# A change to a kernel

A Trainium2 kernel in Tile. Each change is traced through the code before it is run; then its result is given, and at the end why.

## The inputs

From the reference program:

~~~python
D_MODEL = 1024
BATCH = 1
SEQ = 512
DEPTH = 2
GRID_W = 64
CTX_LEN = 256
EPS = 1e-6
N_MOD = 6
ATTN_HEADS = 8
ATTN_KV_HEADS = 2
HEAD_DIM = 64
AXIS_DIM = HEAD_DIM // 2
ROPE_THETA = 10000.0
Q_BLOCK = 128
SSM_HEADS = 8
SSM_HEAD_DIM = 64
SSM_D_INNER = SSM_HEADS * SSM_HEAD_DIM
SSM_GROUPS = 2
SSM_STATE = 64
SSM_CONV_W = 3
SSM_CHUNK = 128
SSM_CONV_DIM = SSM_D_INNER + 2 * SSM_GROUPS * SSM_STATE
Q_DIM = ATTN_HEADS * HEAD_DIM
KV_DIM = ATTN_KV_HEADS * HEAD_DIM
IDX_K = Q_DIM
IDX_V = IDX_K + KV_DIM
IDX_Z = IDX_V + KV_DIM
IDX_XBC = IDX_Z + SSM_D_INNER
IDX_DT = IDX_XBC + SSM_CONV_DIM
IN_PROJ_DIM = IDX_DT + 2 * SSM_HEADS
MIX_OUT_DIM = Q_DIM + SSM_D_INNER
SC_CONV_W = 3
FFN_HIDDEN = -(-(8 * D_MODEL) // (3 * 256)) * 256
N_EVEN = (DEPTH + 1) // 2
N_ODD = DEPTH // 2
kernel_name = "hybrid_gqa_ssd_shortconv_dit_block"
~~~

The reference program's inputs, by name, type and shape:

~~~text
x: float32 [1, 512, 1024]
c: float32 [1, 1024]
ctx: float32 [1, 256, 1024]
c_ctx: float32 [1024]
ada_w: float32 [2, 1024, 6144]
ada_b: float32 [2, 6144]
norm_mix: float32 [2, 1024]
norm_ffn: float32 [2, 1024]
ffn_w_gate: float32 [2, 1024, 2816]
ffn_w_up: float32 [2, 1024, 2816]
ffn_w_down: float32 [2, 2816, 1024]
hy_w_in: float32 [1, 1024, 2064]
hy_q_norm: float32 [1, 64]
hy_k_norm: float32 [1, 64]
hy_conv_w: float32 [1, 3, 768]
hy_conv_b: float32 [1, 768]
hy_dt_bias: float32 [1, 2, 8]
hy_a_log: float32 [1, 2, 8]
hy_d_skip: float32 [1, 8]
hy_ssm_norm: float32 [1, 512]
hy_w_out: float32 [1, 1024, 1024]
sc_w_in: float32 [1, 1024, 3072]
sc_conv_w: float32 [1, 3, 1024]
sc_w_out: float32 [1, 1024, 1024]
final_norm: float32 [1024]
~~~

## The kernel

This version passes the check below. Parts that the changes do not touch are left out, as marked.

~~~python
from contextlib import ExitStack
import numpy as np
import concourse.bass as bass
from concourse import mybir
F32 = mybir.dt.float32
F32R = mybir.dt.float32r
I32 = mybir.dt.int32
AF = mybir.ActivationFunctionType
ALU = mybir.AluOpType
AX = mybir.AxisListType
PSUM = bass.MemoryType.PSUM
P = 128
D = 1024
KC = D // P
T = 512
# ... lines 16 to 23 stand in the diff
                  ("conv_w", 18), ("conv_b", 6), ("d_skip", 4), ("ssm_norm", 4), ("sc_conv", 24)):
    VEC[_name] = (_at, _n)
    _at += _n
# ... lines 27 to 34 stand in the diff
        self.tiles = [pool.tile([P, n // TC, nk, TC], F32R, name=f"{name}_{x}") for x in ("hi", "lo")]
    def at(self, k, e=None):
        return [a[:, :, k, :] if e is None else a[:, e, k, :] for a in self.tiles]
    def tok(self, k, c):
        return [a[:, c // 2, k, (c % 2) * P:(c % 2) * P + P] for a in self.tiles]
def halves(ap):
    return ap.rearrange("p (a b) -> p a b", a=2)
class Block:
    def __init__(self, ctx, tc, t):
# ... lines 44 to 47 left out
        for q in range(4):
            self.plan.append((t["w_kvd"][:, 2 * q:2 * q + 2, :], 544))
        for q in range(4):
            self.plan.append((t["w_q"][:, 2 * q:2 * q + 2, :], 1024))
        for j in range(10):
            self.plan.append((t["w_f"][j], 1024))
# ... lines 54 to 61 left out
    def pool(self, name, bufs=1, **kw):
        return self.ctx.enter_context(self.tc.tile_pool(name=name, bufs=bufs, **kw))
    def pump(self, n, queue=None):
        queue = self.queue if queue is None else queue
        while n > 0 and queue:
            try:
                next(queue[0])
                n -= 1
            except StopIteration:
                queue.pop(0)
    def split(self, hi, lo, src):
        nc = self.nc
        nc.scalar.copy(hi, src)
        nc.vector.tensor_tensor(lo, src, hi.bitcast(F32), ALU.subtract)
# ... lines 76 to 97 left out
    def tick(self, cols):
        while self.due:
# ... lines 100 to 104 left out
            wait = next(job, None)
            if wait is None:
                self.due.pop(0)
# ... lines 108 to 112 left out
    def rsqrt(self, pool, v, n):
# ... lines 114 to 118 left out
        nc.vector.tensor_scalar(y.bitcast(I32), h.bitcast(I32), -1, 0x5F3759DF, ALU.mult, ALU.add)
        nc.vector.tensor_scalar(h, v, -0.5, None, ALU.mult)
        for _ in range(3):
            nc.vector.tensor_tensor(t, y, y, ALU.mult)
            nc.vector.tensor_tensor(t, t, h, ALU.mult)
            nc.vector.scalar_tensor_tensor(y, t, 1.5, y, ALU.add, ALU.mult)
        return y
    def vec(self, name, i=0, n=None):
        at, m = VEC[name]
        return self.vecs[:, at + i:at + i + (m - i if n is None else n)]
    def row(self, name):
        at, m = ROW[name]
        return self.rows[:, at:at + m]
    def con(self, name, n=128):
        return self.cons[:, CON[name]:CON[name] + n]
    def setup(self):
        nc, t = self.nc, self.t
        self.cp = self.pool("const")
        self.wp = self.pool("weights")
        self.act = Pair(self.pool("hidden"), "act", KC)
        self.ps = self.pool("ps", space=PSUM)
        cp = self.cp
        self.vecs = cp.tile([P, NVEC], F32, name="vecs")
        self.rows = cp.tile([P, NROW], F32, name="rows")
        self.cons = cp.tile([P, NCON], F32, name="cons")
        nc.scalar.dma_start(out=self.vecs, in_=t["vecs"])
# ... lines 145 to 154 stand in the diff
        nc.scalar.activation(th, cc, AF.Tanh, scale=0.5)
        nc.vector.tensor_scalar(th, th, 1.0, 0.5, ALU.add, ALU.mult)
        nc.vector.tensor_tensor(self.sc, th, cc, ALU.mult)
        self.mod = cp.tile([P, 2, 6, KC], F32, name="mod")
        self.cmod = cp.tile([P, 2, KC], F32, name="cmod")
        self.gsc = cp.tile([P, 2, 2, KC], F32, name="gsc")
        self.cgsc = cp.tile([P, KC], F32, name="cgsc")
    def psA(self, shape=(P, 512)):
        return self.ps.tile(list(shape), F32, name="psA", tag="A", bufs=3)
    def psV(self, shape=(P, 512)):
        return self.ps.tile(list(shape), F32, name="psV", tag="V", bufs=1)
    def psS(self):
        return self.ps.tile([P, 1024], F32, name="psS", tag="S", bufs=2)
    def ada_first(self, pool, jobs):
        nc, t = self.nc, self.t
        for n, j in enumerate((0, 2, 1, 3)):
            part, half = j // 2, j % 2
            acc = self.psS()
            for q in range(4):
                w = pool.tile([P, 2, 512], F32, name="adaw", tag="adaw", bufs=8)
                nc.sync.dma_start(out=w, in_=t["ada"][0, j, :, 2 * q:2 * q + 2, :])
# ... lines 176 to 181 left out
            nc.scalar.copy(r2, acc[0:2, 0:512])
            cols = self.psA((P, 4, 2))
            for n in range(4):
                nc.tensor.matmul(cols[:, n, :], lhsT=r2[:, n * P:(n + 1) * P], rhs=self.ident[0:2, 0:2],
                                 start=True, stop=True)
            hs = slice(4 * half, 4 * half + 4)
            b = self.vec("ada_b", 4 * j, 4)
            nc.vector.tensor_tensor(self.mod[:, 0, part, hs], cols[:, :, 0], b, ALU.add)
            nc.vector.tensor_tensor(self.cmod[:, part, hs], cols[:, :, 1], b, ALU.add)
            if part == 1:
                g = self.vec("norm_mix", 4 * half, 4)
                nc.vector.scalar_tensor_tensor(self.gsc[:, 0, 0, hs], self.mod[:, 0, 1, hs], 1.0, g, ALU.add, ALU.mult)
                nc.vector.scalar_tensor_tensor(self.cgsc[:, hs], self.cmod[:, 1, hs], 1.0, g, ALU.add, ALU.mult)
                yield half
    def ada_rest(self, pool, layer, parts, acc=None, bufs=2):
        nc, t = self.nc, self.t
        for part in parts:
            for j in range(2):
# ... lines 200 to 214 left out
                ps = self.psA((P, 4))
                for n in range(4):
                    nc.tensor.matmul(ps[:, n:n + 1], lhsT=a[:, n * P:(n + 1) * P], rhs=self.con("ones", 1),
                                     start=True, stop=True)
# ... lines 219 to 231 left out
        per = xt.shape[1] // groups
# ... lines 233 to 264 left out
    def square(self, xt, d, e):
# ... lines 266 to 276 left out
        nc.gpsimd.tensor_tensor(self.acc[:, ts], self.acc[:, ts], sq, ALU.add)
    def renorm(self, terms, use):
        nc = self.nc
        yield 3500
        ss = self.psA((P, 2))
        for i in range(2):
            for x in terms:
                nc.tensor.matmul(ss[:, i:i + 1], lhsT=x[:, i * P:(i + 1) * P], rhs=self.con("ones", 1),
                                 start=(x is terms[0]), stop=(x is terms[1]))
        r = self.chain(self.np, ss, 2, 1.0 / D, EPS)
        yield 8500
        use(self.bcast(r, 2)[0])
    def hybrid(self):
# ... lines 290 to 294 left out
        with tc.tile_pool(name="start", bufs=1) as sp:
            ct = sp.tile([P, KC, TC], F32, name="ctxT")
            xt = sp.tile([P, KC, T], F32, name="xT0")
# ... lines 298 to 300 left out
            def scale(a, n):
                rb = sp.tile([P, n], F32, name="rb", tag=f"rb{n}")
                nc.scalar.copy(rb, self.rstd(sp, a, n))
                for k in range(KC):
                    nc.gpsimd.tensor_tensor(a[:, k], a[:, k], rb, ALU.mult)
            def first():
                load(ct, "ctxT")
                load(xt, "xT")
                scale(ct, TC)
            for half in self.ada_first(sp, [first, lambda: scale(xt, T)]):
                for k in range(4 * half, 4 * half + 4):
                    for a, g, s, o in ((ct, self.cgsc, self.cmod[:, 0], hc), (xt, self.gsc[:, 0, 0], self.mod[:, 0, 0], h)):
                        nc.vector.tensor_scalar(a[:, k], a[:, k], g[:, k:k + 1], s[:, k:k + 1], ALU.mult, ALU.add)
                        self.split(*o.at(k), halves(a[:, k]) if a is xt else a[:, None, k])
        with tc.tile_pool(name="mix", bufs=1) as mp:
            return self.mixer(mp, h, hc, hcp)
    def mixer(self, mp, h, hc, hcp):
# ... lines 318 to 324 stand in the diff
        scm = tc.tile_pool(name="ssm", bufs=1)
        sm = scm.__enter__()
        ppm = tc.tile_pool(name="proj", bufs=1, side="right")
        pp = ppm.__enter__()
        ada = [self.ada_rest(pp, 0, (2,), bufs=1)]
        kvl = [self.psA() for _ in range(3)] + [self.psV()]
        kvc = self.psS()
        kv = [kvc[:, 0:272], kvc[:, 512:784]] + [p[:, 0:272] for p in kvl]
        for q in range(4):
            w = self.take()
            wv = [a[:, :544].rearrange("p (a b) -> p a b", a=2) for a in w]
            for i in range(2):
                k = 2 * q + i
                for c in range(CHUNKS):
                    self.mm3(kv[c], hc.tok(k, c) if c < 2 else h.tok(k, c - 2), [wv[0][:, i], wv[1][:, i]], k == 0, k == KC - 1)
            self.pump(1, ada)
        ssk = pp.tile([P, CHUNKS, 2], F32, name="ssk")
        ssq = pp.tile([P, 4, 8], F32, name="ssq")
        kn = pp.tile([P, CHUNKS, 2, 64], F32, name="kn")
        qn = qd[:, :, :, 0, :]
        for c in range(CHUNKS):
            k3 = kv[c][:, 0:128].rearrange("p (a b) -> p a b", a=2)
            sq = pp.tile([P, 2, 64], F32, name="ksq", tag="ksq", bufs=2)
            nc.scalar.activation(sq, k3, AF.Square)
            nc.vector.tensor_reduce(ssk[:, c, :], sq, AX.X, ALU.add)
            nc.scalar.copy(kn[:, c], k3)
            nc.vector.tensor_copy(vz[:, c, :, 64:128], kv[c][:, 128:256].rearrange("p (a b) -> p a b", a=2))
            nc.vector.tensor_tensor(dt[:, c, :], kv[c][:, 256:272], self.row("dt_bias"), ALU.add)
        qs = [self.psS(), self.psS()]
        qp = [qs[i // 2][:, (i % 2) * 512:][:, :512] for i in range(4)]
        for q in range(4):
# ... lines 356 to 361 left out
            self.pump(1, ada)
        for c in range(4):
            q3 = qp[c].rearrange("p (a b) -> p a b", a=8)
            sq = pp.tile([P, T], F32, name="cs_a", tag="cs_a512", bufs=2).rearrange("p (a b) -> p a b", a=8)
            nc.scalar.activation(sq, q3, AF.Square)
            nc.vector.tensor_reduce(ssq[:, c, :], sq, AX.X, ALU.add)
            nc.scalar.copy(qn[:, c], q3)
        self.queue.append(self.heads_prep(mp, pp, ssk, ssq, kn, qn, kt, qd))
        xf = sm.tile([P, 4, T], F32, name="xf")
        zf = sm.tile([P, 4, T], F32, name="zf")
        bf = sm.tile([P, T], F32, name="bf")
        cf = sm.tile([P, T], F32, name="cf")
        xtok = sm.tile([P, CHUNKS, T], F32, name="xtok")
        btok = sm.tile([P, CHUNKS, 2, 2, 64], F32, name="btok")
        sd = {"xtok": xtok, "btok": btok, "hin": [sm.tile([P, 512], F32, name=f"hin{c}") for c in range(4)]}
        self.ssd_decay(mp, dt, sd)
        cw = sm.tile([P, 24], F32, name="half_conv")
        at = VEC["conv_w"][0]
        nc.vector.tensor_scalar(cw, self.vecs[:, at:at + 24], 0.5, None, ALU.mult)
# ... lines 381 to 387 stand in the diff
                self.mm3(pl, a, h.at(k), k == 0, k == KC - 1)
                if pc is not None:
                    self.mm3(pc, a, hc.at(k, 0), k == 0, k == KC - 1)
            if j < 6:
                dst = xf[:, j] if j < 4 else (bf if j == 4 else cf)
                self.conv_silu(pool, dst, pl, cw, j, T)
                self.to_tok(j, dst, 2, 4, xtok, btok)
                if pc is not None:
                    dc = pool.tile([P, TC], F32, name="ctx_f", tag="ctx_f", bufs=1)
                    self.conv_silu(pool, dc, pc, cw, j, TC)
                    self.to_tok(j, dc, 0, 2, xtok, btok)
            else:
# ... lines 400 to 406 stand in the diff
            self.pump(2)
            self.pump(1, ada)
        self.pump(1000)
        self.pump(1000, ada)
        ppm.__exit__(None, None, None)
        hcp.__exit__(None, None, None)
        m = self.act
        scm2 = tc.tile_pool(name="ssm2", bufs=1, reuse_waits="tile")
# ... lines 415 to 428 stand in the diff
        scm.__exit__(None, None, None)
        return m
    def heads_prep(self, mp, pp, ssk, ssq, kn, qn, kt, qd):
        nc = self.nc
        rk = self.head_rstd(pp, ssk.rearrange("p a b -> p (a b)"), 12)
        rq = self.head_rstd(pp, ssq.rearrange("p a b -> p (a b)"), 32)
        tabs = {}
        cos = self.con("cos").rearrange("p (a b) -> p a b", a=4)
        sin = self.con("sin").rearrange("p (a b) -> p a b", a=4)
        for nm in ("k_norm", "q_norm"):
            g = self.row(nm)
            tt = pp.tile([P, 4, 4, 32], F32, name=nm + "_tab")
            for i, (tb, o) in enumerate(((cos, 0), (sin, 32), (sin, 0), (cos, 32))):
                nc.gpsimd.tensor_tensor(tt[:, i], tb, g[:, None, o:o + 32].broadcast_to([P, 4, 32]), ALU.mult)
            tabs[nm] = tt
        yield
        for c in range(CHUNKS):
            kd = pp.tile([P, 2, 2, 64], F32, name="kd", tag="kd", bufs=1)
            kr = kn[:, c]
            nc.vector.tensor_tensor(kr, kr, rk[:, 2 * c:2 * c + 2, None].broadcast_to([P, 2, 64]), ALU.mult)
            if c < 2:
                g = self.row("k_norm")
                nc.vector.tensor_tensor(kd, kr[:, :, None, :].broadcast_to([P, 2, 2, 64]),
                                        g[:, None, None, :].broadcast_to([P, 2, 2, 64]), ALU.mult)
            else:
                self.rope(pp, kd, kr, tabs["k_norm"][:, :, c - 2, :], 2)
            tp = self.psA((P, 2, P))
            col = (512 + c * P) if c < 2 else (c - 2) * P
            for g in range(2):
                nc.tensor.transpose(out=tp[:, g, :], in_=kd[:, g].rearrange("p a b -> p (a b)"), identity=self.ident)
            for g in range(2):
                kk = kt[g][:, col:col + P]
                nc.scalar.copy(kk, tp[:, g, :])
                nc.vector.tensor_tensor(kk[64:128], tp[64:128, g, :], kk[64:128].bitcast(F32), ALU.subtract)
            if c % 2:
                yield
        for c in range(4):
            nc.vector.tensor_tensor(qn[:, c], qn[:, c], rq[:, 8 * c:8 * c + 8, None].broadcast_to([P, 8, 64]),
                                    ALU.mult)
            yield
            self.rope(pp, qd[:, c], qn[:, c], tabs["q_norm"][:, :, c, :], 8)
            yield
    def head_rstd(self, pool, ss, n):
        nc = self.nc
        v = pool.tile([P, n], F32, name=f"hr{n}")
        nc.vector.tensor_scalar(v, ss, 1.0 / 64, EPS, ALU.mult, ALU.add)
        return self.rsqrt(pool, v, n)
    def rope(self, pool, dst, src, tab, nh):
        nc = self.nc
        a, b = src[:, :, 0:32], src[:, :, 32:64]
        tb = [tab[:, i, None, :].broadcast_to([P, nh, 32]) for i in range(4)]
        uv = []
        for i, j in ((0, 1), (2, 3)):
# ... lines 482 to 485 left out
            uv.append((u, v))
        for (u, v), o, op in zip(uv, (0, 32), (ALU.subtract, ALU.add)):
            for e in range(2):
                (nc.vector, nc.gpsimd)[e].tensor_tensor(dst[:, :, e, o:o + 32], u, v, op)
    def conv_silu(self, pool, dst, ps, cw, j, n):
# ... lines 491 to 493 left out
        nc.scalar.activation(acc, ps, AF.Identity, bias=cw[:, 18 + j:19 + j], scale=cw[:, 6 + j:7 + j])
        nc.vector.scalar_tensor_tensor(acc[:, 1:n], ps[:, 0:n - 1], cw[:, j:j + 1], acc[:, 1:n], ALU.mult, ALU.add)
        nc.vector.scalar_tensor_tensor(acc[:, 0:n - 1], ps[:, 1:n], cw[:, 12 + j:13 + j], acc[:, 0:n - 1],
                                       ALU.mult, ALU.add)
        nc.scalar.activation(th, acc, AF.Tanh)
        nc.vector.scalar_tensor_tensor(dst, th, 1.0, acc, ALU.add, ALU.mult)
    def to_tok(self, j, src, c0, nc_, xtok, btok):
# ... lines 501 to 503 left out
        tp = self.psA((P, nc_, P))
        for c in range(nc_):
            nc.tensor.transpose(out=tp[:, c, :], in_=src[:, c * P:(c + 1) * P], identity=self.ident)
        if j < 4:
            nc.scalar.copy(xtok[:, c0:c0 + nc_, j * P:(j + 1) * P], tp)
        else:
            s = tp.rearrange("p c (g n) -> p c g n", g=2)
            for c in range(nc_):
                nc.scalar.copy(btok[:, c0 + c], s[:, c, :, None, :].broadcast_to([P, 2, 2, 64]))
    def ssd_decay(self, mp, dt, sd):
        nc, tc = self.nc, self.tc
        f96 = lambda n: mp.tile([P, CHUNKS, 16], F32, name=n)
        aneg = mp.tile([P, 16], F32, name="aneg")
        nc.scalar.activation(aneg, self.row("a_log"), AF.Exp)
        nc.vector.tensor_scalar(aneg, aneg, -1.0, None, ALU.mult)
        u, w, s, p = f96("sp_u"), f96("sp_w"), f96("sp_s"), f96("sp_p")
        nc.vector.scalar_tensor_tensor(u, dt, -1.0, dt, ALU.mult, ALU.min)
        nc.scalar.activation(u, u, AF.Exp)
        nc.vector.tensor_scalar(w, u, 2.0, None, ALU.add)
        nc.vector.reciprocal(w, w)
        nc.vector.tensor_tensor(w, w, u, ALU.mult)
        nc.vector.tensor_tensor(s, w, w, ALU.mult)
        nc.vector.tensor_scalar(p, s, 2.0 / 17, 2.0 / 15, ALU.mult, ALU.add)
        for i in range(6, -1, -1):
            nc.vector.tensor_tensor(p, p, s, ALU.mult)
# ... lines 529 to 559 stand in the diff
                    xw[:, e], sd["xtok"][:, c, g * 256:(g + 1) * 256].rearrange("p (a b) -> p a b", a=4),
                    sd["wd"][:, c, 8 * e + 4 * g:8 * e + 4 * g + 4, None].broadcast_to([P, 4, 64]), ALU.mult)
            lo, n = 256 * dirs[0], 256 * len(dirs)
            nc.tensor.matmul(st[:, lo:lo + n], lhsT=sd["btok"][:, c, g].rearrange("p a b -> p (a b)"),
                             rhs=xw.rearrange("p a b c -> p (a b c)")[:, lo:lo + n], start=True, stop=True)
            for e in dirs:
                r = slice(64 * e, 64 * e + 64)
                out.append((g, e, st[r, 256 * e:256 * e + 256]))
        return out
    def ssd_advance(self, sd, dst, src, st, c, e):
        nc = self.nc
        r = slice(64 * e, 64 * e + 64)
        for g, ee, ps in st:
            if ee != e:
                continue
            gs = slice(256 * g, 256 * g + 256)
            if src is None:
                nc.vector.tensor_copy(dst[r, gs], ps)
                continue
            nc.gpsimd.tensor_tensor(
                dst[r, gs].rearrange("p (a b) -> p a b", a=4), src[r, gs].rearrange("p (a b) -> p a b", a=4),
                sd["dec"][r, c, 8 * e + 4 * g:8 * e + 4 * g + 4, None].broadcast_to([64, 4, 64]), ALU.mult)
            nc.vector.tensor_tensor(dst[r, gs], dst[r, gs], ps, ALU.add)
    def ssd_context(self, pp, sd):
# ... lines 584 to 597 stand in the diff
        yield
    def ssd(self, mp, sm, m, dt, xf, zf, bf, cf, sd, feature):
        nc, tc = self.nc, self.tc
        hin, xtok = sd["hin"], sd["xtok"]
        cdup = [sm.tile([P, T], F32, name=f"cdup{g}") for g in range(2)]
        for g in range(2):
            for e in range(2):
# ... lines 605 to 615 stand in the diff
        for c in (3, 0, 1, 2):
            for g in range(2):
                unit = self.ssd_unit(sp, c, g, dt, sd, bf, cf, cdup, xf, y)
                next(unit)
                if prev is not None:
                    next(prev, None)
                prev = unit
                yield
        next(prev, None)
        yield
        spm.__exit__(None, None, None)
        with tc.tile_pool(name="gate", bufs=1) as sp:
            for j in range(4):
                nc.vector.tensor_tensor(y[:, j], y[:, j], zf[:, j], ALU.mult)
            yield
            r = self.chain(sp, self.stats(sp, y, T, 2), 8, 1.0 / 256, 4 * EPS)
            yield
            rb = self.bcast(r, 4, 2)
            for j in range(4):
                u = sp.tile([P, T], F32, name="yu", tag="yu", bufs=2)
                nc.vector.scalar_tensor_tensor(u, y[:, j], self.vec("ssm_norm", j, 1), rb[j // 2], ALU.mult, ALU.mult)
                self.split(*m.at(4 + j), halves(u))
# ... lines 638 to 683 stand in the diff
            fs = slice((2 * g + j) * P, (2 * g + j + 1) * P)
            nc.tensor.matmul(yp[:, j], lhsT=xtok[:, cc, fs], rhs=mt[:, 2 * j:2 * j + 2], start=True, stop=False)
            nc.tensor.matmul(yp[:, j], lhsT=hin[:, fs], rhs=ce[:, 2 * j:2 * j + 2], start=False, stop=True)
            for i in range(2):
                r = slice(64 * i, 64 * i + 64)
# ... lines 689 to 757 stand in the diff
        order = list(range(nk)) if order is None else order
        def load(ahead=2):
            out = {}
            for k0 in range(0, nk, KC):
                w = self.take(ahead - k0 // KC)
                for k in range(k0, min(k0 + KC, nk)):
                    out[k] = [a[:, (k - k0) * P:(k - k0 + 1) * P] for a in w]
            return out
        def accumulate(d, w, e=None, ps=None, ks=order):
            ts = slice(0, T) if e is None else slice(TC * e, TC * e + TC)
            ps = self.psA()[:, ts] if ps is None else ps
            for k in ks:
                self.mm3(ps, w[k], m.at(k, e), k == order[0], k == order[-1])
            if ks[-1] != order[-1]:
                return ps
            nc.vector.scalar_tensor_tensor(xt[:, d, ts], ps, gate[:, d:d + 1], xt[:, d, ts], ALU.mult, ALU.add)
            return self.square(xt, d, e)
        if lead:
            ws = [load(2 - d) for d in range(lead)]
            part = [accumulate(d, ws[d], ks=order[:-1]) for d in range(lead)]
            for d in range(lead):
                accumulate(d, ws[d], ps=part[d], ks=order[-1:])
        for d in range(lead, KC - tail):
            accumulate(d, load())
            self.pump(3)
        ws = [load(2 - i) for i in range(tail)]
        for e in range(2):
            for i, d in enumerate(range(KC - tail, KC)):
                terms = accumulate(d, ws[i], e)
            job = self.renorm(terms, lambda rb, e=e: between(e, rb))
            self.due.append((job, next(job)))
    def entry(self, xt, i, j):
        nc = self.nc
        gsc, sh = self.gsc[:, i, j, :], self.mod[:, i, 3 * j, :]
        def run(e, rb):
            ts = slice(TC * e, TC * e + TC)
            for k in range(KC):
                u = self.np.tile([P, TC], F32, name="nm_u", tag="nm_u", bufs=3)
                nc.vector.tensor_tensor(u, xt[:, k, ts], rb, ALU.mult)
                if k % 2:
                    nc.vector.tensor_scalar(u, u, gsc[:, k:k + 1], sh[:, k:k + 1], ALU.mult, ALU.add)
# ... lines 799 to 804 left out
    def ffn(self, i, xt, after, bg=None):
        nc, tc, t = self.nc, self.tc, self.t
        with tc.tile_pool(name=f"ffn{i}", bufs=1) as fp:
# ... lines 808 to 839 left out
    def shortconv(self, xt, after):
        nc, tc, t = self.nc, self.tc, self.t
        with tc.tile_pool(name="sconv", bufs=1) as fp:
            m = Pair(fp, "sconv_h", KC)
            self.flush(1)
            for j in range(KC):
                ps = [self.psA() for _ in range(2)] + [self.psS()[:, 0:512]]
# ... lines 847 to 864 left out
    def run(self):
# ... lines 866 to 868 left out
        with tc.tile_pool(name="xres", bufs=1) as xp, ExitStack() as es:
# ... lines 870 to 890 left out
def _cols(v):
    v = np.asarray(v).reshape(-1)
    return v.reshape(-1, P).T
def _tiles(w, n):
    k, m = w.shape
    return w.reshape(k // P, P, m // n, n).transpose(2, 1, 0, 3)
def _layout(i):
    f = {k: np.asarray(v) for k, v in i.items()}
    even = np.concatenate([np.arange(0, 64, 2), np.arange(1, 64, 2)])
    hp = lambda n: np.concatenate([h * 64 + even for h in range(n)])
    w = f["hy_w_in"][0]
    a = {}
    a["xT"] = f["x"][0].T.reshape(KC, P, T).transpose(1, 0, 2)
    a["ctxT"] = f["ctx"][0].T.reshape(KC, P, TC).transpose(1, 0, 2)
    kv = np.concatenate([w[:, 512:640][:, hp(2)], w[:, 640:768], w[:, 2048:2064]], axis=1)
    a["w_kvd"] = kv.reshape(KC, P, 272).transpose(1, 0, 2)
    a["w_q"] = w[:, :512][:, hp(8)].reshape(KC, P, 512).transpose(1, 0, 2)
    a["w_f"] = _tiles(np.concatenate([w[:, 1280:2048], w[:, 768:1280]], axis=1), P)
    a["w_o"] = _tiles(f["hy_w_out"][0], P)
    a["w_gu"] = np.stack([np.stack([_tiles(f["ffn_w_gate"][l], P), _tiles(f["ffn_w_up"][l], P)], axis=1)
                          for l in range(2)])
    a["w_dn"] = np.stack([_tiles(f["ffn_w_down"][l], P) for l in range(2)])
    s = f["sc_w_in"][0]
    a["w_sc"] = np.stack([_tiles(s[:, q * D:(q + 1) * D], P) for q in range(3)], axis=1)
    a["w_so"] = _tiles(f["sc_w_out"][0], P)
    a["ada"] = np.stack([_tiles(f["ada_w"][l], 512) for l in range(2)])
    parts = [_cols(f["c"]), _cols(f["c_ctx"]), _cols(f["ada_b"]), _cols(f["norm_mix"]), _cols(f["norm_ffn"]),
             _cols(f["final_norm"]), _cols(f["hy_conv_w"][0]), _cols(f["hy_conv_b"]),
             _cols(np.repeat(f["hy_d_skip"][0], 64)), _cols(f["hy_ssm_norm"]), _cols(f["sc_conv_w"][0])]
    a["vecs"] = np.concatenate(parts, axis=1)
    r = np.concatenate([f["hy_dt_bias"][0].reshape(-1), f["hy_a_log"][0].reshape(-1), f["hy_q_norm"][0][even],
                        f["hy_k_norm"][0][even]])
    a["rows"] = np.broadcast_to(r[None], (P, NROW))
    con = np.zeros((P, NCON), np.float32)
    q = np.arange(P)
    le = q[:, None] <= q[None, :]
    ge = q[:, None] >= q[None, :]
# ... lines 928 to 942 stand in the diff
    import concourse.bacc as _bacc
    import concourse.tile as _tile
    from concourse.bass_utils import run_bass_kernel_spmd as _run
    arrays = _layout(inputs)
    nc = _bacc.Bacc("TRN2", target_bir_lowering=False, num_devices=1)
    t = {k: nc.dram_tensor(k, v.shape, mybir.dt.from_np(v.dtype), kind="ExternalInput").ap() for k, v in arrays.items()}
    t["out"] = nc.dram_tensor("out", (P, KC, T), F32, kind="ExternalOutput").ap()
# ... lines 950 to 954 left out
    return np.ascontiguousarray(o.transpose(2, 1, 0).reshape(1, T, D))
~~~

## The check

Each version is built for the chip and then run in the instruction-level simulator with its race detector on. The run must end, and the outputs must be finite and agree with the reference within bounds. A version can fail by a data race, a semaphore race, a deadlock, NaN or inf, wrong values, a read of memory that it has not written, or a refusal by the build. The simulator fills memory that was never written with NaN and refuses most reads of bytes that still belong to an earlier tile. Tile gives a tile its slot at its first write; tiles of one tag take their slots in the order in which the code first writes them, while other ready work may be reordered; a deadlock over slots is found when the kernel is built.

## Change 1, to the kernel above

~~~diff
--- before.py
+++ after.py
@@ -16,8 +16,8 @@
 TC = 256
 NF = 22
 EPS = 1e-6
+NEG = -1e30
 CHUNKS = 6
-NEG = -1e30
 VEC = {}
 _at = 0
 for _name, _n in (("c", 8), ("c_ctx", 8), ("ada_b", 96), ("norm_mix", 16), ("norm_ffn", 16), ("final", 8),
@@ -27,8 +27,8 @@
 NVEC = _at
 ROW = {"dt_bias": (0, 16), "a_log": (16, 16), "q_norm": (32, 64), "k_norm": (96, 64)}
 NROW = 160
-CON = {"ident": 0, "tri_le": 128, "tri_ge": 256, "neg_f": 384, "neg_b": 512, "ones": 640, "cos": 768, "sin": 896}
-NCON = 1024
+CON = {"ident": 0, "tri_le": 128, "tri_ge": 256, "ones": 384, "cos": 512, "sin": 640}
+NCON = 768
 class Pair:
     def __init__(self, pool, name, nk, n=T):
         self.n = n
@@ -145,10 +145,6 @@
         nc.scalar.dma_start(out=self.cons, in_=t["cons"])
         nc.scalar.dma_start(out=self.rows, in_=t["rows"])
         self.ident = self.con("ident")
-        self.ident_r = cp.tile([P, P], F32R, name="ident_r")
-        self.neg_r = cp.tile([P, 2, P], F32R, name="neg_r")
-        nc.gpsimd.tensor_copy(self.ident_r, self.ident)
-        nc.gpsimd.tensor_copy(self.neg_r, self.cons[:, CON["neg_f"]:CON["neg_f"] + 256].rearrange("p (a b) -> p a b", a=2))
         self.sc = cp.tile([P, 2, KC], F32, name="silu_c")
         cc = self.vecs[:, 0:16].rearrange("p (a b) -> p a b", a=2)
         th = cp.tile([P, 2, KC], F32, name="silu_t")
@@ -318,7 +314,7 @@
         nc, tc, t = self.nc, self.tc, self.t
         kt = [mp.tile([P, 768], F32R, name=f"kt{g}") for g in range(2)]
         vz = mp.tile([P, CHUNKS, 2, 192], F32, name="vz")
-        nc.gpsimd.memset(vz, 0.0)
+        nc.gpsimd.memset(vz, 1.0)
         dt = mp.tile([P, CHUNKS, 16], F32, name="dt")
         qd = mp.tile([P, 4, 8, 2, 64], F32, name="qd")
         self.xd = {}
@@ -381,7 +377,7 @@
         def feature(j, pool, tag):
             w = self.take()
             wv = [a.rearrange("p (a b) -> p a b", a=KC) for a in w]
-            pb = self.psS()
+            pb = self.psS() if j < 6 else self.psA()
             pl, pc = pb[:, 0:512], (pb[:, 512:768] if j < 5 else None)
             for k in range(KC):
                 a = [wv[0][:, k], wv[1][:, k]]
@@ -400,7 +396,7 @@
                 th = pool.tile([P, 4, P], F32, name="cs_t", tag=tag, bufs=2).rearrange("p a b -> p (a b)")
                 nc.scalar.activation(th, pl, AF.Tanh, scale=0.5)
                 nc.vector.scalar_tensor_tensor(zf[:, j - 6], th, 1.0, pl, ALU.add, ALU.mult)
-        for j in range(8):
+        for j in range(6):
             feature(j, pp, "cs_t512")
             if j == 4:
                 self.queue.append(self.ssd_context(pp, sd))
@@ -415,14 +411,17 @@
         sm = scm2.__enter__()
         apm = tc.tile_pool(name="attn", bufs=1, side="right", reuse_waits="tile")
         ap = apm.__enter__()
+        self.ssd_masks(sm, sd)
         s = self.ssd(mp, sm, m, dt, xf, zf, bf, cf, sd, lambda j, pool: feature(j, pool, "ce"))
         ada = [self.ada_rest(None, 0, (3, 4), xtok[:, 0])]
-        a = self.attention(ap, m, qd, kt, vz)
-        alive = True
+        a = self.attention(ap, m, qd, kt, vz, sd["tri"][:, 5])
+        alive, rounds = True, 0
         while alive:
             alive = next(a, 1) is None
             alive = (next(s, 1) is None) or alive
-            self.pump(1, ada)
+            if rounds:
+                self.pump(2, ada)
+            rounds += 1
         self.pump(1000, ada)
         apm.__exit__(None, None, None)
         scm2.__exit__(None, None, None)
@@ -529,31 +528,43 @@
             nc.vector.tensor_scalar(p, p, 2.0 / (2 * i + 1), None, ALU.add)
         nc.vector.tensor_tensor(p, p, w, ALU.mult)
         nc.vector.scalar_tensor_tensor(dt, dt, 0.0, p, ALU.max, ALU.add)
-        dta = f96("dta")
+        dta = p
         nc.vector.tensor_tensor(dta, dt, aneg[:, None, :].broadcast_to([P, CHUNKS, 16]), ALU.mult)
         ap = self.psA((P, 2, CHUNKS, 16))
         with tc.manual_schedule(engines={mybir.EngineType.PE}):
             nc.tensor.matmul(ap[:, 0, :, 0:8], lhsT=self.con("tri_le"), rhs=dta[:, :, 0:8], start=True, stop=True)
             nc.tensor.matmul(ap[:, 0, :, 8:16], lhsT=self.con("tri_ge"), rhs=dta[:, :, 8:16], start=True, stop=True)
             nc.tensor.matmul(ap[:, 1], lhsT=self.con("ones"), rhs=dta, start=True, stop=True)
-        acs, wd, dec, ea = f96("acs"), f96("wd"), f96("dec"), f96("ea")
+        acs, wd, dec = s, u, w
         nc.vector.tensor_copy(acs, ap[:, 0])
         nc.scalar.activation(dec, ap[:, 1], AF.Exp)
-        nc.scalar.activation(ea, acs, AF.Exp)
         nc.vector.tensor_tensor(wd, ap[:, 1], acs, ALU.subtract)
         nc.scalar.activation(wd, wd, AF.Exp)
         nc.vector.tensor_tensor(wd, wd, dt, ALU.mult)
-        nacs = s
-        nc.vector.tensor_scalar(nacs, acs, -1.0, None, ALU.mult)
-        nhi = mp.tile([P, CHUNKS, 16], F32R, name="nhi")
-        nlo = mp.tile([P, CHUNKS, 16], F32R, name="nlo")
-        self.split(nhi, nlo, nacs)
-        sd.update(acs=acs, wd=wd, dec=dec, ea=ea, nhi=nhi, nlo=nlo)
-    def ssd_states(self, sp, sd, c, dirs, bufs=1):
+        dhi = mp.tile([P, CHUNKS, 16], F32R, name="dta_hi")
+        dlo = mp.tile([P, CHUNKS, 16], F32R, name="dta_lo")
+        self.split(dhi, dlo, dta)
+        sd.update(wd=wd, dec=dec, dta=(dhi, dlo))
+    def ssd_masks(self, mp, sd):
+        nc = self.nc
+        tri = mp.tile([P, 6, P], F32R, name="tri")
+        band = mp.tile([P, 192], F32R, name="band")
+        le, ge, one = self.con("tri_le"), self.con("tri_ge"), self.con("ones")
+        nc.gpsimd.tensor_tensor(tri[:, 0], ge, self.ident, ALU.subtract)
+        nc.gpsimd.tensor_tensor(tri[:, 1], le, self.ident, ALU.subtract)
+        nc.gpsimd.tensor_scalar(tri[:, 2], tri[:, 0].bitcast(F32), NEG, None, ALU.mult)
+        nc.gpsimd.tensor_scalar(tri[:, 3], tri[:, 1].bitcast(F32), NEG, None, ALU.mult)
+        nc.gpsimd.tensor_copy(tri[:, 4], self.ident)
+        nc.gpsimd.tensor_copy(tri[:, 5], one)
+        nc.gpsimd.tensor_scalar(band[:, 0:128], one, 0.0, None, ALU.mult)
+        nc.gpsimd.tensor_scalar(band[:, 128:192], one[:, 0:64], 0.0, None, ALU.mult)
+        nc.gpsimd.tensor_copy(band[:, 64:128], one[:, 0:64])
+        sd.update(tri=tri, band=band)
+    def ssd_states(self, sp, sd, c, dirs, tag):
         nc = self.nc
         out = []
         for g in range(2):
-            xw = sp.tile([P, 2, 4, 64], F32, name="xw", tag="xw", bufs=bufs)
+            xw = sp.tile([P, 512], F32, name="xw", tag=tag, bufs=2).rearrange("p (a b c) -> p a b c", a=2, b=4)
             st = self.psA()
             for e in dirs:
                 nc.gpsimd.tensor_tensor(
@@ -584,14 +595,14 @@
         nc = self.nc
         hin = sd["hin"]
         hrun, held = hin[1], hin[2]
-        st0 = self.ssd_states(pp, sd, 0, (0, 1))
+        st0 = self.ssd_states(pp, sd, 0, (0, 1), "cs_a512")
         self.ssd_advance(sd, hrun, None, st0, 0, 0)
         for g, e, ps in st0:
             if e == 1:
                 nc.vector.tensor_copy(held[64:128, 256 * g:256 * g + 256], ps)
         held0 = [(g, 1, held[64:128, 256 * g:256 * g + 256]) for g in range(2)]
         yield
-        st1 = self.ssd_states(pp, sd, 1, (0, 1))
+        st1 = self.ssd_states(pp, sd, 1, (0, 1), "cs_a512")
         self.ssd_advance(sd, hrun, None, st1, 1, 1)
         self.ssd_advance(sd, hin[0], hrun, st1, 1, 0)
         self.ssd_advance(sd, hin[3], hrun, held0, 0, 1)
@@ -605,11 +616,15 @@
                 nc.sync.dma_start(out=cdup[g][64 * e:64 * e + 64], in_=cf[64 * g:64 * g + 64])
         spm = tc.tile_pool(name="chunk", bufs=1, reuse_waits="tile")
         sp = spm.__enter__()
+        feature(6, sp)
+        feature(7, sp)
+        yield
+        feature(8, sp)
         for a, b in ((0, 3), (1, 2), (2, 1)):
             for f, t, e in ((a, a + 1, 0), (b, b - 1, 1)):
-                self.ssd_advance(sd, hin[t], hin[f], self.ssd_states(sp, sd, 2 + f, (e,), 2), 2 + f, e)
-            if a < 2:
-                feature(8 + a, sp)
+                self.ssd_advance(sd, hin[t], hin[f], self.ssd_states(sp, sd, 2 + f, (e,), "da"), 2 + f, e)
+            if a == 0:
+                feature(9, sp)
             yield
         y = xf
         prev = None
@@ -638,46 +653,39 @@
             yield
     def ssd_unit(self, sp, c, g, dt, sd, bf, cf, cdup, xf, y):
         nc, tc = self.nc, self.tc
-        acs, nhi, nlo, ea, hin, xtok = (sd[n] for n in ("acs", "nhi", "nlo", "ea", "hin", "xtok"))
+        hin, xtok, tri, band = (sd[n] for n in ("hin", "xtok", "tri", "band"))
         hin = hin[c]
         cc = c + 2
         sl = slice(c * P, (c + 1) * P)
         r = slice(64 * g, 64 * g + 64)
-        cbs = sp.tile([P, P], F32, name="cbs", tag="cbs", bufs=2)
+        lp = self.psS().rearrange("p (e h l) -> p e h l", e=2, h=4)
+        ep = self.psA((P, 4, P))
+        for e, nm in enumerate(("tri_le", "tri_ge")):
+            hs = slice(8 * e + 4 * g, 8 * e + 4 * g + 4)
+            nc.tensor.matmul(lp[:, e], lhsT=tri[:, 4], rhs=tri[:, 2 + e, None, :].broadcast_to([P, 4, P]),
+                             start=True, stop=False)
+            for i, d in enumerate(sd["dta"]):
+                w = sp.tile([P, 4, P], F32R, name="da", tag="da", bufs=2)
+                nc.gpsimd.tensor_tensor(w, self.con(nm)[:, None, :].broadcast_to([P, 4, P]),
+                                        d[:, cc, hs, None].bitcast(F32).broadcast_to([P, 4, P]), ALU.mult)
+                nc.tensor.matmul(lp[:, e], lhsT=tri[:, e], rhs=w, start=False, stop=(i == 1))
+                nc.tensor.matmul(ep, lhsT=band[:, 64 - 64 * e:192 - 64 * e], rhs=w, start=(e == 0 and i == 0),
+                                 stop=(e == 1 and i == 1))
         cb = self.psA((P, P))
         nc.tensor.matmul(cb, lhsT=bf[r, sl], rhs=cf[r, sl], start=True, stop=True)
+        cbs = sp.tile([P, P], F32, name="cbs", tag="cbs", bufs=2)
         nc.scalar.copy(cbs, cb)
-        ed = sp.tile([P, 4, 2, 64], F32, name="ed", tag="ed", bufs=1)
-        nc.gpsimd.tensor_copy(ed, ea[:, cc].rearrange("p (e h) -> p h e", e=2)[:, 4 * g:4 * g + 4, :, None]
-                              .broadcast_to([P, 4, 2, 64]))
-        lp = self.psS().rearrange("p (e h l) -> p e h l", e=2, h=4)
-        for e in range(2):
-            hs = slice(8 * e + 4 * g, 8 * e + 4 * g + 4)
-            with tc.manual_schedule(engines={mybir.EngineType.PE}):
-                nc.tensor.matmul(lp[:, e], lhsT=self.ident_r, rhs=self.neg_r[:, e, None, :].broadcast_to([P, 4, P]),
-                                 start=True, stop=False)
-                for nn in (nhi, nlo):
-                    nc.tensor.matmul(lp[:, e], lhsT=self.ident_r, rhs=nn[:, cc, hs, None].broadcast_to([P, 4, P]),
-                                     start=False, stop=False)
-                for i in range(4):
-                    k = 8 * e + 4 * g + i
-                    nc.tensor.matmul(lp[:, e, i], lhsT=acs[:, cc, k:k + 1].broadcast_to([P, P]), rhs=self.ident,
-                                     start=False, stop=(i == 3))
+        ce = sp.tile([P, 4, P], F32, name="ce", tag="ce", bufs=2)
+        nc.scalar.activation(ce, ep, AF.Exp)
         lx = sp.tile([P, 2, 4, P], F32, name="lx", tag="lx", bufs=2)
         nc.scalar.activation(lx, lp, AF.Exp)
-        for e in range(2):
-            hs = slice(8 * e + 4 * g, 8 * e + 4 * g + 4)
-            (nc.gpsimd, nc.vector)[e].tensor_tensor(lx[:, e], lx[:, e], dt[:, cc, hs, None].broadcast_to([P, 4, P]),
-                                                    ALU.mult)
+        nc.vector.tensor_tensor(ce, ce, cdup[g][:, None, sl].broadcast_to([P, 4, P]), ALU.mult)
         mt = lx[:, 0]
-        nc.vector.tensor_tensor(mt, mt, lx[:, 1], ALU.add)
+        nc.gpsimd.tensor_tensor(mt, mt, dt[:, cc, 4 * g:4 * g + 4, None].broadcast_to([P, 4, P]), ALU.mult)
+        for i in range(4):
+            k = 8 + 4 * g + i
+            nc.vector.scalar_tensor_tensor(mt[:, i], lx[:, 1, i], dt[:, cc, k:k + 1], mt[:, i], ALU.mult, ALU.add)
         nc.vector.tensor_tensor(mt, mt, cbs[:, None, :].broadcast_to([P, 4, P]), ALU.mult)
-        ep = self.psA((P, 4, P))
-        for i in range(4):
-            nc.tensor.matmul(ep[:, i], lhsT=ed[:, i].rearrange("p a b -> p (a b)"), rhs=self.ident,
-                             start=True, stop=True)
-        ce = sp.tile([P, 4, P], F32, name="ce", tag="ce", bufs=2)
-        nc.vector.tensor_tensor(ce, ep, cdup[g][:, None, sl].broadcast_to([P, 4, P]), ALU.mult)
         yield
         yp = self.psA((P, 2, 2, P))
         for j in range(2):
@@ -689,69 +697,99 @@
                 pr = 2 * g + j
                 nc.vector.scalar_tensor_tensor(y[r, pr, sl], xf[r, pr, sl], self.vec("d_skip", pr, 1)[r],
                                                yp[r, j, i], ALU.mult, ALU.add)
-    def attn_queries(self, ap, qd, hf, pr):
-        nc = self.nc
-        tp = self.psA((P, 2, 2, P))
-        for hh in range(2):
-            for i in range(2):
-                nc.tensor.transpose(out=tp[:, hh, i], in_=qd[:, 2 * hf + i, 2 * pr + hh].rearrange("p a b -> p (a b)"),
-                                    identity=self.ident)
-        qh = [ap.tile([P, 2, 2, P], F32R, name=n, tag=n, bufs=2) for n in ("q_hi", "q_lo")]
-        self.split(qh[0], qh[1], tp)
-        return qh
-    def attn_scores(self, ap, qh, kt, hh):
+    def attn_prep(self, ap, qd, k1, n, ones):
         nc, tc = self.nc, self.tc
-        out = []
-        for i in range(2):
+        tp = self.psA((P, 4, P))
+        for c in range(4):
+            nc.tensor.transpose(out=tp[:, c], in_=qd[:, c, n].rearrange("p a b -> p (a b)"), identity=self.ident)
+        q1, q2 = (ap.tile([P, T], F32R, name=x, tag=x, bufs=2) for x in ("q1", "q2"))
+        tp = tp.rearrange("p a b -> p (a b)")
+        nc.scalar.copy(q1, tp)
+        nc.vector.tensor_tensor(q2[0:64], tp[0:64], q1[0:64].bitcast(F32), ALU.subtract)
+        yield q1, q2
+        mx = ap.tile([P, 4], F32, name="mx", tag="mx", bufs=2)
+        for c in range(4):
             s = self.psS()
-            with tc.manual_schedule(engines={mybir.EngineType.PE}):
-                for c0, n in ((0, 512), (512, 256)):
-                    for x in range(2):
-                        nc.tensor.matmul(s[:, c0:c0 + n], lhsT=qh[x][:, hh, i], rhs=kt[:, c0:c0 + n],
-                                         start=(x == 0), stop=(x == 1))
-            sv = s[:, 0:768]
-            mx = ap.tile([P, 1], F32, name="mx", tag="mx", bufs=4)
-            nc.vector.tensor_reduce(mx, sv, AX.X, ALU.max)
-            nc.vector.tensor_scalar(mx, mx, -0.125, None, ALU.mult)
-            e = ap.tile([P, 768], F32, name="ex", tag="ex", bufs=4)
-            sm = ap.tile([P, 1], F32, name="sm", tag="sm", bufs=4)
-            nc.scalar.activation(e, sv, AF.Exp, bias=mx, scale=0.125, accum_out=sm)
-            nc.vector.reciprocal(sm, sm)
-            nc.vector.tensor_scalar(e, e, sm, None, ALU.mult)
-            out.append(e)
-        return out
-    def attn_values(self, ap, ps, vz, av, hh):
-        nc = self.nc
+            for c0, m in ((0, 512), (512, 256)):
+                nc.tensor.matmul(s[:, c0:c0 + m], lhsT=q1[:, c * P:c * P + P], rhs=k1[:, c0:c0 + m],
+                                 start=True, stop=True)
+            nc.vector.tensor_reduce(mx[:, c:c + 1], s[:, 0:768], AX.X, ALU.max)
+            yield
+        dm = ap.tile([P, 4, P], F32R, name="dm", tag="dm", bufs=2)
+        nc.gpsimd.tensor_tensor(dm, self.ident[:, None, :].broadcast_to([P, 4, P]),
+                                mx[:, :, None].broadcast_to([P, 4, P]), ALU.mult)
+        mb = self.psA()
+        nc.tensor.matmul(mb, lhsT=ones, rhs=dm, start=True, stop=True)
+        nc.scalar.copy(q2[64:128], mb[64:128])
+    def attn_head(self, ap, q, kt, vz, u, hh):
+        nc, tc = self.nc, self.tc
         vs = slice(64, 192) if hh == 0 else slice(0, 128)
-        for c in range(0, CHUNKS, 2):
-            tp = self.psA((P, 2, 2, P))
+        av = self.psV()
+        es = {}
+        def scores(c):
+            s = self.psS()
             for a in range(2):
-                for i in range(2):
-                    nc.tensor.transpose(out=tp[:, a, i], in_=ps[i][:, (c + a) * P:(c + a + 1) * P], identity=self.ident)
-            pt = ap.tile([P, 2, 2, P], F32, name="pt", tag="pt", bufs=3)
-            (nc.vector.tensor_copy if c == 2 else nc.scalar.copy)(pt, tp)
+                ks = slice((c + a) * P, (c + a + 1) * P)
+                for x in range(2):
+                    nc.tensor.matmul(s[:, a * T:a * T + T], lhsT=kt[x][:, ks], rhs=q[x], start=(x == 0), stop=(x == 1))
+            es[c] = ap.tile([P, 2, T], F32, name="ex", tag="ex", bufs=2)
+            nc.scalar.activation(es[c].rearrange("p a b -> p (a b)"), s, AF.Exp, scale=0.125)
+        def values(c):
+            e = es.pop(c)
             for a in range(2):
                 kc = c + a + 2 if c < 4 else c + a - 4
-                nc.tensor.matmul(av, lhsT=vz[:, kc, vs], rhs=pt[:, a], start=(hh == 0 and c + a == 0),
-                                 stop=(hh == 1 and c + a == CHUNKS - 1))
-    def attention(self, ap, m, qd, kt, vz):
-        heads = [(hf, pr, hh) for hf in range(2) for pr in range(4) for hh in range(2)]
-        qh, ps, av = {}, {}, {}
-        def scores(n):
-            hf, pr, hh = heads[n]
-            if hh == 0:
-                qh[n // 2] = self.attn_queries(ap, qd, hf, pr)
-            ps[n] = self.attn_scores(ap, qh[n // 2], kt[pr // 2], hh)
+                nc.tensor.matmul(av, lhsT=vz[:, kc, vs], rhs=e[:, a], start=(c + a == 0), stop=(c + a == CHUNKS - 1))
         scores(0)
         yield
-        for n, (hf, pr, hh) in enumerate(heads):
-            if n + 1 < len(heads):
-                scores(n + 1)
-            if hh == 0:
-                av = self.psV((P, 2, P))
-            self.attn_values(ap, ps.pop(n), vz[:, :, pr // 2], av, hh)
-            if hh == 1:
-                self.split(*m.at(pr, hf), av.rearrange("p a b -> p (a b)"))
+        scores(2)
+        yield
+        values(0)
+        scores(4)
+        yield
+        values(2)
+        yield
+        values(4)
+        r, o = slice(64 * hh, 64 * hh + 64), slice(64 - 64 * hh, 128 - 64 * hh)
+        nc.vector.reciprocal(u[r], av[o])
+        nc.vector.tensor_tensor(u[r], av[r], u[r], ALU.mult)
+    def attention(self, ap, m, qd, kt, vz, ones):
+        nc = self.nc
+        kt = [(k, ap.tile([P, 768], F32R, name=f"kn{g}")) for g, k in enumerate(kt)]
+        for k, kn in kt:
+            nc.gpsimd.tensor_copy(kn[0:64], k[0:64].bitcast(F32))
+            nc.gpsimd.tensor_scalar(kn[64:128].rearrange("p (a b) -> p a b", b=P),
+                                    self.con("ones")[64:128, None, :].broadcast_to([64, 6, P]), -1.0 / 64, None, ALU.mult)
+        prep = lambda n: self.attn_prep(ap, qd, kt[n // 4][0], n, ones)
+        p = prep(0)
+        q = next(p)
+        for _ in p:
+            pass
+        yield
+        nxt = prep(1)
+        qn = next(nxt)
+        for n in range(8):
+            if n % 2 == 0:
+                u = ap.tile([P, T], F32, name="ao", tag="ao", bufs=1)
+            head = self.attn_head(ap, q, kt[n // 4], vz[:, :, n // 4], u, n % 2)
+            next(head)
+            next(nxt, None)
+            next(nxt, None)
+            next(head)
+            yield
+            next(nxt, None)
+            next(nxt, None)
+            next(head)
+            next(head)
+            next(nxt, None)
+            next(head, None)
+            if n % 2:
+                self.split(*m.at(n // 2), halves(u))
+            q = qn
+            if n < 6:
+                nxt = prep(n + 2)
+                qn = next(nxt)
+            else:
+                nxt = iter(())
             yield
     def project(self, xt, m, gate, between, nk=KC, order=None, tail=1, lead=0):
         nc = self.nc
@@ -928,15 +966,13 @@
     con[:, 0:128] = np.eye(P)
     con[:, 128:256] = le
     con[:, 256:384] = ge
-    con[:, 384:512] = np.where(le, 0.0, NEG)
-    con[:, 512:640] = np.where(ge, 0.0, NEG)
-    con[:, 640:768] = 1.0
+    con[:, 384:512] = 1.0
     tok = np.arange(T)
     inv = (1.0 / (np.float32(10000.0) ** (np.arange(0, 32, 2, dtype=np.float32) / np.float32(32)))).astype(np.float32)
     ang = np.concatenate([(tok // 64).astype(np.float32)[:, None] * inv, (tok % 64).astype(np.float32)[:, None] * inv],
                          axis=1)
-    con[:, 768:896] = np.cos(ang).reshape(4, P, 32).transpose(1, 0, 2).reshape(P, 128)
-    con[:, 896:1024] = np.sin(ang).reshape(4, P, 32).transpose(1, 0, 2).reshape(P, 128)
+    con[:, 512:640] = np.cos(ang).reshape(4, P, 32).transpose(1, 0, 2).reshape(P, 128)
+    con[:, 640:768] = np.sin(ang).reshape(4, P, 32).transpose(1, 0, 2).reshape(P, 128)
     a["cons"] = con
     return {k: np.ascontiguousarray(v) for k, v in a.items()}
 def kernel(**inputs):
~~~

### Trace

1. Hunks in order.
- `NEG` moves. `CON` loses the two masks: ones 384, cos 512, sin 640, `NCON` 768. `ident_r` and `neg_r` go.
- `vz` is memset to 1.0.
- `feature` takes `psA` for j >= 6, and the projection loop is `range(6)`.
- `ssd_masks` is called after `apm` opens; attention gets `sd["tri"][:, 5]`; ada skips round 0, then pumps 2.
- `ssd_decay` aliases dta=p, acs=s, wd=u, dec=w and splits dta into `dta_hi`/`dta_lo`.
- `ssd_masks` fills `tri` [P,6,128] and `band` [P,192].
- `ssd_states` takes a tag: "cs_a512" in `pp`, "da" in `sp`.
- `ssd` runs features 6 to 9.
- `ssd_unit` builds `lp` and `ep` from `w`.
- Attention becomes `attn_prep`, `attn_head` and a new driver.
- `_layout` offsets change.

2. Constants. The layout writes ones at 384:512, cos at 512:640 and sin at 640:768. These equal `CON`, and `con` defaults to 128 columns. `NEG` is still defined at module level before its use in `ssd_masks`. Whether an omitted line names `ident_r` cannot be seen; every printed use is removed.

3. Does the aliasing in `ssd_decay` kill a live value? `u` is last read in `w*u`, `s` in the polynomial loop, `w` in `p*w`, and `p` in `max(dt,0)+p`. Then `dta = p` is written, `acs = s` is copied from `ap[:, 0]`, `dec = w` and `wd = u` follow. `split(dhi, dlo, dta)` reads p, which nothing overwrites. All four are dead before reuse.

4. Masks. `tri[:,0]` is ge minus identity, so [p,s]=1 for p>s; `tri[:,1]` is p<s. `tri[:,2]` and `tri[:,3]` are those times -1e30, giving -1e30 or -0, no inf. `band` gets zeros over 0:128 and 128:192, then ones over 64:128; all 192 columns are written. These overlapping writes are on GpSimd for the same partitions, and Tile tracks the WAW. All operands are SBUF, as GpSimd requires.

5. `lp` by hand, e=0: `w[p,i,l]` = (p<=l)·dta[p]. With `lhsT=tri[:,0]` the sum over s<p<=l equals acs[l]-acs[s] for s<=l, and 0 for s>l. The identity matmul adds -1e30 where s>l. This is the old `neg_f` form. For e=1, p<s and p>=l gives acs_b[l]-acs_b[s], masked where s<l, as `neg_b` did. Exponents are at most about 0, so no overflow.

6. `ep`: e=0 uses `band[:, 64:192]`, ones in output rows 0:64; e=1 uses `band[:, 0:128]`, ones in rows 64:128. The start flag is set only at e=0, i=0, stop at the last. Can an `lp` start clear the bits of `ep`? The Trainium skill's PSUM page says a first matmul clears the 2 KiB bank it writes. `lp[:, 0]` and `lp[:, 1]` are 4·128·4 = 2048 bytes, one bank each, and `ep` is another tile in its own bank. Interleaving is harmless. exp(ep) reproduces the old `ea` laid out (e,n) by l, and the product with `cdup` is unchanged.

7. `mt`: GpSimd multiplies lx[:,0] by dt columns 4g to 4g+3; DVE adds lx[:,1,i]·dt[k], k = 8+4g+i. The same sum as before, then times `cbs`, written just above.

8. Tags. "da" has bufs=2 and 2 KiB in both `ssd_states` and `ssd_unit`; "ce" is shared by `feature` and `ssd_unit`, both 2. `ce`, `lx` live across the unit yield; unit n+1's first half runs, then `next(prev)` finishes n, before unit n+2 asks for a slot. Two suffice. With dirs=(1,), `xw[:, 1]` is written and columns 256:512 read, so nothing unwritten is touched.

9. Do late features read `h` after `m` is written, if both are `self.act`? Round 0 runs features 6 and 7; round 1 the first half of head 0, then features 8 and 9; `self.split(*m.at(...))` comes first at n=1. All reads precede in program order, and Tile tracks the WAR. zf[:, 0..3] is filled before the gate. Weights are taken in order 6, 7, 8, 9, matching the plan of ten `w_f`. The omitted body of `ada_rest` is not judged.

10. Attention scores. `kt` rows 0:64 are k_hi, 64:128 k_lo; q1 is rounded q in both halves. kt·q1 = q_hi(k_hi+k_lo). `kn` rows 0:64 are k_hi, 64:128 are -1/64; q2 rows 0:64 are q_lo, 64:128 the max. kn·q2 = q_lo·k_hi - max. `mb`: ones times diag(mx[:,c]) puts mx[l,c] in every row. Rounding of the max is common to all keys of a query, so it cancels in the quotient. Only q_lo·k_lo is lost, a second-order term.

11. Is q2[64:128] written before its head reads it? `prep` yields q, then four times; the fifth further `next` writes q2. The driver calls `next(nxt, None)` 2+2+1 = 5 times per head. For head 0 the `for _ in p` loop drains it. n=5 creates prep(7), n=6 drains it, n=7 uses it. q1/q2 with two buffers: prep(n+2) comes after head n is finished.

12. Head. Nexts: scores 0; scores 2; yield; values 0 and scores 4; values 2; values 4 and normalise. `ex` has two slots, and values(0) precedes scores(4). `av` in psV is first written after the mid yield and read out before the next, so it is not live across other generators. Chunks: c=0..3 map to kc 2..5, c=4 to 0,1, matching kt columns 512 up for the context.

13. Normalisation: hh=0 takes vz 64:192, rows 0:64 = values, 64:128 = sums from the ones; hh=1 the mirror. `nc.vector.reciprocal(u[r], av[o])` reads PSUM at partition 64 and writes at 0. Is the shift legal? The Trainium skill's VectorE page tracks input and output start quadrants separately and states no rule that they must match, so they likely may differ. The following product has one PSUM input. `u` halves are both written before `split`.

14. PSUM: tags 3 + 1 + 2·2 = 8 banks, as before. Live psA in code order: two `st`, or `ep` plus `cb`; none cross a yield. SBUF: attention gains about 2 KiB, masks 3.75 KiB; const loses 2.5 KiB, mix about 1.9 KiB minus the swap of nhi/nlo, chunk 2 KiB. No growth of note.

15. The riskiest access is the max row, q2[64:128] with its ones/-1/64 trick; it closes with the fifth `next(nxt, None)` before `q = qn`. Next is the partition-shifted reciprocal. No fault was followed to a failure; the forecast is a pass, with residual doubt over unseen lines.

Verdict before the run: it passes the check (chance of passing: 83 in 100).

### Result

The version passed the check.

## Why change 1 passed

A near version was refused by the build:

~~~text
ValueError: Not enough space for pool "proj" with 32.5 kb per partition, max_allocated=0 in MemoryType.SB. There was 28.03125 kb per partition left
  Pool allocated at kernel.py:324
  line 983, in kernel: with ExitStack() as ctx:
~~~

From that version to this one (the hunks that bear on the fault; 5 others are left out):

~~~diff
--- before.py
+++ after.py
@@ -313,5 +313,5 @@
     def mixer(self, mp, h, hc, hcp):
         nc, tc, t = self.nc, self.tc, self.t
-        kt = [[mp.tile([P, 768], F32R, name=f"{n}{g}") for n in ("kt", "kn")] for g in range(2)]
+        kt = [mp.tile([P, 768], F32R, name=f"kt{g}") for g in range(2)]
         vz = mp.tile([P, CHUNKS, 2, 192], F32, name="vz")
         nc.gpsimd.memset(vz, 1.0)
@@ -412,4 +412,5 @@
         apm = tc.tile_pool(name="attn", bufs=1, side="right", reuse_waits="tile")
         ap = apm.__enter__()
+        self.ssd_masks(sm, sd)
         s = self.ssd(mp, sm, m, dt, xf, zf, bf, cf, sd, lambda j, pool: feature(j, pool, "ce"))
         ada = [self.ada_rest(None, 0, (3, 4), xtok[:, 0])]
@@ -533,5 +529,5 @@
         nc.vector.tensor_tensor(p, p, w, ALU.mult)
         nc.vector.scalar_tensor_tensor(dt, dt, 0.0, p, ALU.max, ALU.add)
-        dta = f96("dta")
+        dta = p
         nc.vector.tensor_tensor(dta, dt, aneg[:, None, :].broadcast_to([P, CHUNKS, 16]), ALU.mult)
         ap = self.psA((P, 2, CHUNKS, 16))
@@ -540,5 +536,5 @@
             nc.tensor.matmul(ap[:, 0, :, 8:16], lhsT=self.con("tri_ge"), rhs=dta[:, :, 8:16], start=True, stop=True)
             nc.tensor.matmul(ap[:, 1], lhsT=self.con("ones"), rhs=dta, start=True, stop=True)
-        acs, wd, dec = s, f96("wd"), f96("dec")
+        acs, wd, dec = s, u, w
         nc.vector.tensor_copy(acs, ap[:, 0])
         nc.scalar.activation(dec, ap[:, 1], AF.Exp)
@@ -549,4 +545,7 @@
         dlo = mp.tile([P, CHUNKS, 16], F32R, name="dta_lo")
         self.split(dhi, dlo, dta)
+        sd.update(wd=wd, dec=dec, dta=(dhi, dlo))
+    def ssd_masks(self, mp, sd):
+        nc = self.nc
         tri = mp.tile([P, 6, P], F32R, name="tri")
         band = mp.tile([P, 192], F32R, name="band")
@@ -561,5 +560,5 @@
         nc.gpsimd.tensor_scalar(band[:, 128:192], one[:, 0:64], 0.0, None, ALU.mult)
         nc.gpsimd.tensor_copy(band[:, 64:128], one[:, 0:64])
-        sd.update(wd=wd, dec=dec, dta=(dhi, dlo), tri=tri, band=band)
+        sd.update(tri=tri, band=band)
     def ssd_states(self, sp, sd, c, dirs, tag):
         nc = self.nc
@@ -752,8 +751,13 @@
         values(4)
         r, o = slice(64 * hh, 64 * hh + 64), slice(64 - 64 * hh, 128 - 64 * hh)
-        rs = ap.tile([P, T], F32, name="rs", tag="rs", bufs=1)
-        nc.vector.reciprocal(rs[r], av[o])
-        nc.vector.tensor_tensor(u[r], av[r], rs[r], ALU.mult)
+        nc.vector.reciprocal(u[r], av[o])
+        nc.vector.tensor_tensor(u[r], av[r], u[r], ALU.mult)
     def attention(self, ap, m, qd, kt, vz, ones):
+        nc = self.nc
+        kt = [(k, ap.tile([P, 768], F32R, name=f"kn{g}")) for g, k in enumerate(kt)]
+        for k, kn in kt:
+            nc.gpsimd.tensor_copy(kn[0:64], k[0:64].bitcast(F32))
+            nc.gpsimd.tensor_scalar(kn[64:128].rearrange("p (a b) -> p a b", b=P),
+                                    self.con("ones")[64:128, None, :].broadcast_to([64, 6, P]), -1.0 / 64, None, ALU.mult)
         prep = lambda n: self.attn_prep(ap, qd, kt[n // 4][0], n, ones)
         p = prep(0)
~~~

SBUF while `proj` is open was the easiest thing to break. The rule comes from the message: `proj` asked for 32.5 KiB per partition and 28.03125 KiB was left, so it was 4.46875 KiB (4576 bytes) short. `mix` stays open around `proj`, so every `mp` tile counts against it.

The near version kept three groups in `mp` that this one does not. The two `kn` tiles take 2·768·4 = 6144 bytes. `tri` takes 3072 and `band` 768. Separate `dta`, `wd` and `dec` take 3·384 = 1152. That is 11136 bytes (10.875 KiB) in all, so about 38.9 KiB is left here, before any padding. Likely either `kn` alone or the other 4992 bytes alone would have cleared the shortfall; not run.

The lines that keep it right are `self.ssd_masks(sm, sd)`, with `sm` the `ssm2` pool, and the `kn{g}` tiles taken from `ap` in `attention`. Both pools open after `ppm.__exit__` and `hcp.__exit__`. The rest is `dta = p` and `acs, wd, dec = s, u, w`, which reuse tiles whose last reads are past. First uses still follow the writes: `kn` is filled before `prep(0)`, and `ssd_masks` runs before the `ssd` generator is advanced.

On a chip. No chip run of this version is shown, and a pass in the simulator leaves that open.

The trace in hindsight. The forecast was right. Step 3 carried most weight: it shows that the aliased decay tiles are dead before reuse. Steps 5, 6, 10 and 11 close the rewritten arithmetic and the write order of `q2`. One clause of step 12 is false: `av` is live across the fifth `next(nxt, None)`, which advances `attn_prep`. This does no harm, since `attn_prep` takes only `psA` and `psS`. Step 14's space figures recount correctly (const 2.5 KiB, mix 1920 bytes, attention 2 KiB, chunk 2 KiB), but it never asked which pools are open together with `proj`, where the near version failed, and step 15 named another access as riskiest. Steps 2 and 9 set aside omitted lines. The pass settles for the simulator the shifted reciprocal and those unseen lines.

To carry over. When a change adds tiles or moves them between pools, add up bytes at each pool opening over the pools still open there; where the sum does not fit, a tile first needed later can go in a pool opened after the tight one has closed.
